# A change to a kernel

A Trainium2 kernel in Tile. Each change is traced through the code before it is run; then its result is given, and at the end why.

## The inputs

From the reference program:

~~~python
D_MODEL = 1024
BATCH = 1
SEQ = 128
DEPTH = 2
DEC_BATCH = 1
DEC_SEQ = 512
PAST_LEN = 128
GRID_W = 64
GROUP_W = D_MODEL // 4
HEAD_DIM = 64
DA_HEADS = GROUP_W // HEAD_DIM
DA_QK = HEAD_DIM // 2
DA_V = HEAD_DIM
MLA_HEADS = GROUP_W // HEAD_DIM
MLA_NOPE = HEAD_DIM
MLA_ROPE = HEAD_DIM // 2
MLA_V = HEAD_DIM
MLA_Q_LORA = GROUP_W
MLA_KV_LORA = GROUP_W // 2
NA_HEADS = GROUP_W // HEAD_DIM
NA_DIM = HEAD_DIM
NA_KR = 8
NA_KC = 16
CONV_CH = GROUP_W
CONV_W = 31
D_FF = 4 * D_MODEL
ROPE_BASE = 10000.0
QBLK = 128
EPS = 1e-6
N_MOD = 6
IN_SIZES = (2 * DA_HEADS * DA_QK, 2 * DA_HEADS * DA_QK, DA_HEADS * DA_V,
            MLA_Q_LORA, MLA_KV_LORA, MLA_ROPE,
            NA_HEADS * NA_DIM, NA_HEADS * NA_DIM, NA_HEADS * NA_DIM,
            2 * CONV_CH)
IN_COLS = sum(IN_SIZES)
IN_OFFSETS = tuple(int(o) for o in np.cumsum(IN_SIZES)[:-1])
MIX_OUT = DA_HEADS * DA_V + MLA_HEADS * MLA_V + NA_HEADS * NA_DIM + CONV_CH
~~~

The reference program's inputs, by name, type and shape:

~~~text
x_prompt: float32 [1, 128, 1024]
x_sample: float32 [1, 512, 1024]
c: float32 [1, 1024]
cache_da_k: float32 [1, 2, 4, 128, 64]
cache_da_v: float32 [1, 2, 4, 128, 64]
cache_mla_ckv: float32 [1, 2, 128, 128]
cache_mla_krope: float32 [1, 2, 128, 32]
cache_na_k: float32 [1, 2, 4, 128, 64]
cache_na_v: float32 [1, 2, 4, 128, 64]
c_ctx: float32 [1024]
w_mod: float32 [2, 1024, 6144]
b_mod: float32 [2, 6144]
g_norm_mix: float32 [2, 1024]
g_norm_ff: float32 [2, 1024]
w_in: float32 [2, 1024, 2464]
da_lambda_q1: float32 [2, 32]
da_lambda_k1: float32 [2, 32]
da_lambda_q2: float32 [2, 32]
da_lambda_k2: float32 [2, 32]
g_da_subln: float32 [2, 64]
g_mla_q: float32 [2, 256]
w_mla_qup: float32 [2, 256, 384]
g_mla_kv: float32 [2, 128]
w_mla_kvup: float32 [2, 128, 512]
na_rpb: float32 [2, 4, 15, 31]
conv_dw: float32 [2, 31, 256]
conv_b: float32 [2, 256]
conv_ln_g: float32 [2, 256]
conv_ln_b: float32 [2, 256]
w_out: float32 [2, 1024, 1024]
w_ff1: float32 [2, 1024, 4096]
w_ff2: float32 [2, 4096, 1024]
g_final: float32 [1024]
~~~

## The kernel

This version passes the check below. Parts that the changes do not touch are left out, as marked.

~~~python
import math
import numpy as np
import concourse.bass as bass
import concourse.tile as tile
from concourse import mybir
F32 = mybir.dt.float32
F32R = mybir.dt.float32r
AF = mybir.ActivationFunctionType
ALU = mybir.AluOpType
AX = mybir.AxisListType
L = 2
T = 640
NLAT = 512
KEYS = 768
EPS = 1e-6
HALF = ((0, 320), (320, 640))
TABLE_LN = "natural_log_exp_and_others"
# ... lines 18 to 20 left out
MLA_SCALE = 96 ** -0.5
# ... lines 22 to 24 left out
SH1, SC1, G1, SH2, SC2, G2 = range(6)
# ... lines 26 to 43 left out
END = object()
PROGRAM = "S0 mx0 | T2 ev2 ex0 sc1 | PV3 oc3 |".split()
class Builder:
    def __init__(self, tc, sb, ps, d):
# ... lines 48 to 50 left out
        self.gb = [ps.tile([128, 512], F32, name=f"g{i}") for i in range(2)]
        self.sb = [ps.tile([128, 1024], F32, name=f"s{i}") for i in range(3)]
        self.pti = self.fi = self.gi = self.si = self.ti = self.ei = self.oi = self.smi = 0
        self.bg, self.credit = [], 0
        self.x = self.F("x", 0, 8, T)
        rope = self.F("rope", 0, 2, 512)
        self.cosT, self.sinT = rope[:, 0], rope[:, 1]
        self.ident = self.F("ident", 0, 128)
        self.ones = self.F("ones", 0, 128)
        self.bones = self.F("bones", 0, 128)
        self.eps = self.F("eps", 0, 1)
        self.mods = self.F("mods", 0, 2, 2, 48)
        self.gs = self.F("gs", 0, 2, 2, 8)
        self.cb = self.F("c", 0, 2, 1024)
        self.acc = self.F("mla", 6144, T)
        self.rn = self.F("mla", 8704, T)
# ... lines 67 to 72 stand in the diff
    def _view(self, arena, at, shape):
        n = int(np.prod(shape))
        v = arena[:, at // 4:at // 4 + n]
# ... lines 76 to 80 left out
    def F(self, name, off, *shape):
        return self._view(self.fa, F_AT[name] + off, shape)
    def R(self, name, off, *shape):
# ... lines 84 to 90 stand in the diff
    def tmp(self, n=320):
        if n <= 320:
            self.ti += 1
            return self.F("tmp", 1280 * (self.ti % 4), n)
        self.ti = (self.ti // 2 + 1) * 2
# ... lines 96 to 101 stand in the diff
        self.smi += 1
        return self.F("sm", 16 * (self.smi % 16), n)
    def col(self, l, c, n=1):
        return self.F("cols", (l * NCOL + c) * 4, n)
    def mod(self, l, v, which):
        return self.mods[:, l, v, which * 8:which * 8 + 8]
    def split(self, hi, lo, src, lo_eng=None):
        nc = self.nc
        nc.scalar.copy(hi, src)
        (lo_eng or nc.gpsimd).tensor_tensor(out=lo, in0=src, in1=hi.bitcast(F32), op=ALU.subtract)
# ... lines 112 to 129 left out
    def w_get(self):
        n = self.w_n
        self.w_n += 1
        return self.w_hl(n)
    def w_done(self):
        self.w_cut()
# ... lines 136 to 140 left out
    def piece(self, ps, w, kt, cols, mv, t0, t1, m=128):
        for k in range(kt):
            self.mm3(ps, (w[0][:, k, cols:cols + m], w[1][:, k, cols:cols + m]),
                     (mv[0][:, k, t0:t1], mv[1][:, k, t0:t1]), k == 0, k == kt - 1)
# ... lines 145 to 150 left out
    def tick(self, ns=0, steps=1):
        for _ in range(steps):
            for ch in list(self.chains):
                if next(ch, END) is END:
                    self.chains.remove(ch)
        self.fill(ns)
    def finish_chains(self):
        while self.chains:
            self.tick()
    def drain(self, left=0):
        while len(self.bg) > left:
            self.bg.pop(0)[1]()
    def mod_load(self, l, j, slot, eng):
# ... lines 164 to 173 stand in the diff
        for v in range(2):
            nc.vector.tensor_tensor(out=self.mod(l, v, which), in0=self.mod(l, v, which),
                                    in1=self.col(l, C_BMOD + which * 8, 8), op=ALU.add)
    def mod_gain(self, l, site):
        nc = self.nc
        which, g = (SC1, C_GMIX) if site == 0 else (SC2, C_GFF)
        for v in range(2):
            nc.vector.scalar_tensor_tensor(out=self.gs[:, site, v], in0=self.mod(l, v, which), scalar=1.0,
                                           in1=self.col(l, g, 8), op0=ALU.add, op1=ALU.mult)
    def sumsq(self, m, h):
        nc = self.nc
        t0, t1 = HALF[h]
        acc = self.acc[:, t0:t1]
        if m == 0:
            nc.scalar.activation(acc, self.x[:, m, t0:t1], AF.Square)
        else:
            sq = self.tmp()
            nc.scalar.activation(sq, self.x[:, m, t0:t1], AF.Square)
            nc.gpsimd.tensor_tensor(out=acc, in0=acc, in1=sq, op=ALU.add)
    def rsq(self, out, src, scale):
        nc = self.nc
        p = src.shape[0]
        nc.scalar.activation(out, src, AF.Ln, bias=self.eps[:p], scale=scale)
        nc.scalar.activation(out, out, AF.Exp, scale=-0.5)
    def spans(self, h):
        t0, t1 = HALF[h]
        if t1 <= NLAT:
            return [(0, t0, t1)]
        return [(0, t0, NLAT), (1, NLAT, t1)]
# ... lines 203 to 209 stand in the diff
        return r
    def norm(self, l, site, h):
        nc = self.nc
        t0, t1 = HALF[h]
        r = self.rms_r(h)
        yield
        sh = SH1 if site == 0 else SH2
        prev = None
        def low(k, t):
            for v, a, b in self.spans(h):
                nc.vector.scalar_tensor_tensor(out=self.hl[:, k, a:b], in0=t[:, a - t0:b - t0],
                                               scalar=self.mod(l, v, sh)[:, k:k + 1],
                                               in1=self.hh[:, k, a:b].bitcast(F32), op0=ALU.add, op1=ALU.subtract)
        for k in range(8):
            t = self.tmp()
            for v, a, b in self.spans(h):
                u = t[:, a - t0:b - t0]
                nc.vector.scalar_tensor_tensor(out=u, in0=self.x[:, k, a:b], scalar=self.gs[:, site, v, k:k + 1],
                                               in1=r[:, a - t0:b - t0], op0=ALU.mult, op1=ALU.mult)
                nc.scalar.activation(self.hh[:, k, a:b], u, AF.Identity, bias=self.mod(l, v, sh)[:, k:k + 1])
            if prev:
                low(*prev)
            prev = (k, t)
            if k < 7:
                yield
        low(*prev)
    def resid(self, l, which, m, h, ps):
        nc = self.nc
        t0, _ = HALF[h]
# ... lines 239 to 264 left out
    def conv_finish(self, l, dst):
# ... lines 266 to 270 left out
        ps = [self.g(), self.g()]
        for b, (u0, u1, _) in enumerate(seq):
# ... lines 273 to 285 left out
        ps = [self.g(), self.g()]
        for b, (u0, u1, t0) in enumerate(seq):
            for c in range(2):
                nc.tensor.matmul(ps[b][:, 0:u1 - u0], self.ones, z[c][:, t0:t0 + u1 - u0], start=c == 0, stop=c == 1)
        for b, (u0, u1, t0) in enumerate(seq):
            self.rsq(r[:, t0:t0 + u1 - u0], ps[b][:, 0:u1 - u0], 1.0 / 256)
        yield
        for c in range(2):
            for u0, u1, t0 in seq:
                nc.vector.tensor_tensor(out=z[c][:, t0:t0 + u1 - u0], in0=y[c][:, u0:u1], in1=r[:, t0:t0 + u1 - u0],
                                        op=ALU.mult)
            nc.vector.tensor_scalar(out=z[c], in0=z[c], scalar1=lnh[:, 0, c:c + 1], scalar2=lnh[:, 1, c:c + 1],
                                    op0=ALU.mult, op1=ALU.add)
            yield
        nc.scalar.preload_act_table_set(TABLE_TANH)
# ... lines 301 to 306 stand in the diff
        yield
        for c in range(2):
            src = z[c][:, 0:512].rearrange("p (r w) -> p w r", r=8)
            hi, lo = (a[:, c, 0:512].rearrange("p (w r) -> p w r", r=8) for a in dst)
# ... lines 311 to 327 stand in the diff
        wv = tuple(a.rearrange("p (k c) -> p k c", c=128) for a in w)
        for h, (t0, t1) in enumerate(HALF):
            ps = self.g()
            self.piece(ps[0:m, 0:320], wv, 8, 0, (self.hh, self.hl), t0, t1, m)
            if h == 1:
                self.w_done()
            evac(h, ps)
            self.tick(3200 - busy)
    def conv_evac(self, l, c, part):
        nc = self.nc
        def evac(h, ps):
# ... lines 339 to 344 left out
            nl = min(t1, NLAT) - t0
# ... lines 346 to 353 left out
    def in_conv(self, l):
        nc = self.nc
        ws = [self.w_get(), self.w_get()]
        wv = [tuple(a.rearrange("p (k c) -> p k c", c=128) for a in w) for w in ws]
        evs = [self.conv_evac(l, 0, "b"), self.conv_evac(l, 0, "a")]
        for h, (t0, t1) in enumerate(HALF):
            for i in range(2):
                ps = self.g()
                self.piece(ps[:, 0:320], wv[i], 8, 0, (self.hh, self.hl), t0, t1)
                if h == 0 and i == 0:
                    for _ in self.norm(l, 0, 1):
                        pass
                    nc.scalar.preload_act_table_set(TABLE_TANH)
                if h == 1:
                    self.w_done()
# ... lines 369 to 371 left out
        nc.scalar.preload_act_table_set(TABLE_LN)
    def v(self, name):
        return self.A(0 if name == "na" else 6144, 6, 256)
    def in_v(self, l, name):
# ... lines 376 to 382 stand in the diff
            for j in range(5):
                for k in range(4):
                    kk = part * 4 + k
                    tk = slice(j * 128, j * 128 + 128)
                    self.mm3(acc[j], (self.hh[:, kk, tk], self.hl[:, kk, tk]), (wv[0][:, k], wv[1][:, k]),
                             kk == 0, kk == 7)
                if part == 1:
                    nc.scalar.copy(v[:, 5 if j == 4 else j], acc[j])
                self.tick(1000)
            self.w_done()
# ... lines 393 to 397 left out
    def na_evac(self, l, p, kind):
        nc = self.nc
        def evac(h, ps):
# ... lines 401 to 405 left out
            nl = min(t1, NLAT) - t0
# ... lines 407 to 411 left out
    def da_evac(self, l, p, kind):
        nc = self.nc
        def evac(h, ps):
            t0, t1 = HALF[h]
            dst = self.qk_q("da", p) if kind == "q" else self.qk_k("da", p)
            nl = min(t1, NLAT) - t0
            if t1 > NLAT:
                c0 = 512 if kind == "q" else 640
                nc.scalar.copy(dst[:, c0:c0 + 128], ps[:, nl:320])
                if kind == "k":
                    nc.sync.dma_start(self.d["dak"][l, :, p], dst[:, 640:768])
            self.rope(dst[:, t0:t0 + nl], ps[:, 0:nl], t0, nl)
# ... lines 424 to 430 stand in the diff
        for s in srcs:
            sq = self.tmp(n)
# ... lines 433 to 447 stand in the diff
        nc.sync.dma_start(ckv[:, 512:640], self.d["cckv"][l])
        nc.sync.dma_start(kr[64:96, 512:640], self.d["ckr"][l])
        def ev_q(i):
            def evac(h, ps):
                t0, t1 = HALF[h]
                nc.scalar.copy(qd[:, i, t0:t1], ps[:, 0:320])
            return evac
        def ev_kv(h, ps):
            t0, t1 = HALF[h]
            nl = min(t1, NLAT) - t0
            nc.scalar.copy(ckv[:, t0:t0 + nl], ps[:, 0:nl])
            if t1 > NLAT:
                nc.scalar.copy(ckv[:, 640:768], ps[:, nl:320])
        def ev_kr(h, ps):
            t0, t1 = HALF[h]
            nl = min(t1, NLAT) - t0
            if t1 > NLAT:
                nc.scalar.copy(kr[64:96, 640:768], ps[64:96, nl:320])
                nc.sync.dma_start(self.d["mkr"][l], kr[64:96, 640:768])
            self.rope(kr[64:96, t0:t0 + nl], ps[64:96, 0:nl], t0, nl, rows=slice(64, 96))
        def lora():
            for t0, t1 in HALF:
                yield from self.lora_norm([qd[:, 0, t0:t1], qd[:, 1, t0:t1]],
                                          [self.col(l, C_GQ), self.col(l, C_GQ + 1)], 1.0 / 256)
                yield
            for t0, t1 in ((0, 256), (256, 512), (640, 768)):
# ... lines 474 to 484 stand in the diff
    def turn_out(self, u):
        self.pti += 1
        n = u["nb"] * 128
        u["pt"] = self.A(12288 + 2560 * (self.pti % 2), n)
        self.nc.scalar.copy(u["pt"], u["t"][:, 0:n])
    def pv(self, u, p, vals):
        u["o"] = self.g()[:, 0:128]
        for b, v in enumerate(vals):
            self.nc.tensor.matmul(u["o"], v[:, p * 128:p * 128 + 128] if v.shape[1] > 128 else v, u["pt"][:, b * 128:b * 128 + 128],
                                  start=b == 0, stop=b == len(vals) - 1)
    def o_copy(self, u, h, i, row):
# ... lines 496 to 520 left out
    def na_unit(self, l, h, i, orow):
        nc = self.nc
        p, r0 = h // 2, 64 * (h % 2)
        rows = slice(r0, r0 + 64)
        q = self.qk_q("na", p)[rows, i * 128:i * 128 + 128]
        k = self.qk_k("na", p)[rows]
        v = self.v("na")
        nk = 128 if i == 4 else 384
# ... lines 529 to 535 stand in the diff
            nxt, prv = 128 * min(i + 1, 3), 128 * max(i, 1) - 64
            step = abs(prv - nxt)
            lo = min(nxt, prv)
            pair = k[:, lo:lo + 2 * step].rearrange("p (a b) -> p a b", b=step)[:, ::-1 if prv < nxt else 1, 0:64]
            nc.tensor.matmul(sl[:, 0:128], q, pair, start=True, stop=True)
            nc.tensor.matmul(sl[:, 128:256], q, k[:, i * 128:i * 128 + 128], start=True, stop=True)
            nc.tensor.matmul(sl[:, 256:384], q, k[:, 512:640], start=True, stop=True)
        def mx():
            m = u["m"] = self.small()
            if i == 4:
                nc.vector.tensor_reduce(out=m, in_=u["s_"], axis=AX.X, op=ALU.max, negate=True)
            else:
                kind = (0, 1, 1, 2)[i]
                nc.vector.tensor_tensor_reduce(out=u["s_"], in0=u["s_"], in1=self.na_bias(kind), scale=-1.0,
                                               scalar=3e38, op0=ALU.add, op1=ALU.min, accum_out=m)
                if i != 1 and h < 3:
# ... lines 552 to 559 stand in the diff
            "ev": lambda: self.turn_out(u),
            "PV": lambda: self.pv(u, p, [v[:, 5]] if i == 4 else [self.edge(p)[:, i], v[:, i], v[:, 4]]),
            "oc": lambda: self.o_split(u, h, i),
        }
    def mla_unit(self, l, h, i, orow):
        nc = self.nc
        q = self.mq[0:96, h, i * 128:i * 128 + 128]
        k = self.mk[0:96, h]
        v = self.v("na")
        nk = 128 if i == 4 else T
        u = {"nb": nk // 128}
        def S():
            sl = self.slot()
            u["s_"], u["t"] = sl[:, 0:nk], sl
            if i == 4:
                nc.tensor.matmul(sl[:, 0:128], q, k[:, 640:768], start=True, stop=True)
            else:
                nc.tensor.matmul(sl[:, 0:512], q, k[:, 0:512], start=True, stop=True)
                nc.tensor.matmul(sl[:, 512:640], q, k[:, 512:640], start=True, stop=True)
        def mx():
            m = u["m"] = self.small()
# ... lines 581 to 588 stand in the diff
            "ev": lambda: self.turn_out(u),
            "PV": lambda: self.pv(u, h // 2, [v[:, 5]] if i == 4 else [v[:, j] for j in range(5)]),
            "oc": lambda: self.o_split(u, h, i),
# ... lines 592 to 609 stand in the diff
            for b in range(4):
                to = slice(32 * b, 32 * b + 32)
                nc.sync.dma_start(sq[to], (qh, qh, ql, ql)[b][rows])
                nc.sync.dma_start(sk[to], (kh, kl, kh, kl)[b][rows])
    def da_unit(self, l, h, i, orow):
        nc = self.nc
        v = self.v("da")
        st = [self.stk(2 * (h % 2) + c) for c in range(2)]
        nk = 128 if i == 4 else T
        sq = self.F("sq", 40 * (h // 2 % 2), 5, 2)
        u = {"nb": nk // 128}
        def S():
            sl = [self.slot(), self.slot()]
            u["t"] = self.slot()
            u["s_"] = [a[:, 0:nk] for a in sl]
            for c in range(2):
                q, k = st[c][0][:, i * 128:i * 128 + 128], st[c][1]
                if i == 4:
                    nc.tensor.matmul(sl[c][:, 0:128], q, k[:, 640:768], start=True, stop=True)
                else:
                    nc.tensor.matmul(sl[c][:, 0:512], q, k[:, 0:512], start=True, stop=True)
                    nc.tensor.matmul(sl[c][:, 512:640], q, k[:, 512:640], start=True, stop=True)
        def mx():
            u["m"] = [self.small() for _ in range(2)]
            for c in range(2):
# ... lines 635 to 642 stand in the diff
            s = u["s"]
            r = self.small()
            nc.vector.reciprocal(r, s[:, 1:2])
            nc.vector.scalar_tensor_tensor(out=r, in0=r, scalar=self.F("lam", 4 * l, 1), in1=s[:, 0:1],
                                           op0=ALU.mult, op1=ALU.mult)
            e1, e2 = u["ee"]
            u["e"] = e1
            nc.vector.scalar_tensor_tensor(out=e1, in0=e2, scalar=r, in1=e1, op0=ALU.mult, op1=ALU.add)
            nc.gpsimd.tensor_scalar(out=sq[:, i, h % 2:h % 2 + 1], in0=s[:, 0:1], scalar1=s[:, 0:1], scalar2=64.0 * EPS,
                                    op0=ALU.mult, op1=ALU.mult)
        return {
            "S": S, "mx": mx, "ex": ex, "sc": sc, "T": lambda: self.turn(u),
            "ev": lambda: self.turn_out(u),
# ... lines 656 to 713 stand in the diff
        width = 128 * mt
        def one(wv, m, mm, h):
            t0, t1 = HALF[h]
            ps = self.g()
            for k in range(kt):
                a, b = mv[k // 2]
                self.mm3(ps[:, 0:320], (wv[0][:, k, mm * 128:mm * 128 + 128], wv[1][:, k, mm * 128:mm * 128 + 128]),
                         (a[:, k % 2, t0:t1], b[:, k % 2, t0:t1]), k == 0, k == kt - 1)
            return ps
        def after(m, h, ps):
            self.resid(l, G1, m, h, ps)
            if last:
                self.sumsq(m, h)
        if last:
            ws = [tuple(a.rearrange("p (k c) -> p k c", c=width) for a in self.w_get()) for _ in range(ngran)]
            for h in range(2):
                for gi, wv in enumerate(ws):
                    for mm in range(mt):
                        m = gi * mt + mm
                        ps = one(wv, m, mm, h)
                        if h == 1 and mm == mt - 1:
                            self.w_done()
                        after(m, h, ps)
                        yield
            return
        for gi in range(ngran):
            wv = tuple(a.rearrange("p (k c) -> p k c", c=width) for a in self.w_get())
            for mm in range(mt):
                for h in range(2):
                    m = gi * mt + mm
                    ps = one(wv, m, mm, h)
                    if mm == mt - 1 and h == 1:
# ... lines 746 to 778 stand in the diff
                ps = self.g()
                wc = slice(p * 128, p * 128 + 128)
                self.mm3(ps[:, 0:384], (w[0][:, wc], w[1][:, wc]), (cn[0][:, c0:c0 + 384], cn[1][:, c0:c0 + 384]), True, True)
                nc.scalar.copy(self.mk[0:64, 2 * p, c0:c0 + 384], ps[0:64, 0:384])
                nc.vector.tensor_copy(self.mk[0:64, 2 * p + 1, c0:c0 + 384], ps[64:128, 0:384])
                yield
        v = self.v("na")
        for j in range(6):
            ps = self.g()[:, 0:256]
            tk = slice(j * 128, j * 128 + 128)
            self.mm3(ps, (cn[0][:, tk], cn[1][:, tk]), (w[0][:, 256:512], w[1][:, 256:512]), True, True)
            if j == 5:
# ... lines 791 to 796 stand in the diff
        return self._view(self.hd, 0, (4, T)), self._view(self.hd, 10240, (4, T))
    def ff1_half(self, wv, c, m, h):
        t0, t1 = HALF[h]
        ps = self.g()
        self.piece(ps[:, 0:320], wv, 8, 0, (self.hh, self.hl), t0, t1)
        return ps
    def ff1_after(self, ps, c, m, h):
        nc = self.nc
        hi, lo = self.hid(c)
        t0, t1 = HALF[h]
# ... lines 807 to 812 left out
    def ff1(self, c, m):
        wv = tuple(a.rearrange("p (k c) -> p k c", c=128) for a in self.w_get())
# ... lines 815 to 832 left out
        t0, t1 = HALF[h]
        ps = self.g()
# ... lines 835 to 840 left out
    def ff2(self, l, c, q, last):
        wv = tuple(a.rearrange("p (k c) -> p k c", c=256) for a in self.w_get())
# ... lines 843 to 870 left out
    def silu_c(self):
        nc = self.nc
        half = self.F("mla", 0, 1024)
# ... lines 874 to 878 left out
    def start(self):
# ... lines 880 to 882 left out
        ring = [self.F("conv", 4096 * s, 1024) for s in range(8)]
        js = list(range(8, 16)) + list(range(0, 8))
        engs = [nc.sync, nc.scalar]
        for i in range(8):
            self.mod_load(0, js[i], ring[i], engs[i % 2])
        for l in range(L):
            nc.gpsimd.dma_start(self.F("cols", l * NCOL * 4, NCOL), d["cols"][l])
        for k in range(8):
            nc.gpsimd.dma_start(self.x[:, k], d["xT"][:, k])
# ... lines 892 to 897 stand in the diff
                self.mod_load(0, js[i + 8], ring[i % 8], nc.sync)
        nc.sync.dma_start(self.F("ones", 0, 256), d["cst"][:, 1152:1408])
        for _ in range(3):
            self.w_dma()
        nc.sync.dma_start(self.F("rope", 0, 1152), d["cst"][:, 0:1152])
# ... lines 903 to 923 left out
            nc.vector.tensor_scalar(out=self.F("gda", 4 * l, 1), in0=self.col(l, C_GSUB), scalar1=1.0 - init, scalar2=None,
                                    op0=ALU.mult)
    def mod_jobs(self, l, whichs, ring):
        js = [w * 8 + i for w in whichs for i in range(8)]
        n = len(ring)
        state = {"loaded": 0}
        def load():
            i = state["loaded"]
            if i < len(js):
                self.mod_load(l, js[i], ring[i % n], self.nc.sync)
                state["loaded"] += 1
        def job(i):
            if i == 0:
                for _ in range(n):
                    load()
            self.mod_dot(l, js[i], ring[i % n])
            load()
            if js[i] % 8 == 7:
                self.mod_bias(l, js[i] // 8)
                if js[i] // 8 == SC2:
                    self.mod_gain(l, 1)
        return [(2300, lambda i=i: job(i)) for i in range(len(js))]
    def mix(self, l):
        nc, d = self.nc, self.d
        dwh = self.F("dwh", 0, 62)
        nc.vector.tensor_scalar(out=dwh, in0=self.col(l, C_DW, 62), scalar1=0.5, scalar2=None, op0=ALU.mult)
        nc.vector.tensor_scalar(out=self.F("lnh", 0, 4), in0=self.col(l, C_LNG, 4), scalar1=0.5, scalar2=None, op0=ALU.mult)
        self.conv_zero()
        if l == 0:
            for _ in self.norm(l, 0, 0):
# ... lines 954 to 1011 stand in the diff
        if l == 0:
            self.bg = self.mod_jobs(l, [G2], ring) + self.bg
        for c in range(9):
            if c == 1:
                self.drain(min(later, len(self.bg)))
            for q in range(4):
# ... lines 1018 to 1023 left out
                if (c, q) == (8, 1):
                    self.drain()
                    nc.scalar.preload_act_table_set(TABLE_LN)
                    if l + 1 < L:
                        self.mod_gain(l + 1, 0)
                        chain = self.norm(l + 1, 0, 0)
# ... lines 1030 to 1032 left out
                    else:
                        chain = self.final(0)
# ... lines 1035 to 1037 left out
                        for _ in self.final(1):
                            pass
                    return
    def final(self, h):
        nc = self.nc
        gf = self.F("gfin", 0, 8)
        t0, t1 = HALF[h]
        r = self.rms_r(h)
        yield
        for k in range(8):
            nc.vector.scalar_tensor_tensor(out=self.x[:, k, t0:t1], in0=self.x[:, k, t0:t1], scalar=gf[:, k:k + 1],
# ... lines 1049 to 1066 stand in the diff
            for l in range(L):
                with self.tc.tile_pool(name=f"att{l}", bufs=1) as pool:
                    self.at = pool.tile([128, OVER // 4], F32, name=f"at{l}")
                    self.mix(l)
                with self.tc.tile_pool(name=f"ff{l}", bufs=1) as pool:
                    self.hd = pool.tile([128, OVER // 4], F32R, name=f"hd{l}")
                    self.ff(l)
_INS = {
    "xT": (128, 8, T), "cc": (2, 1024), "wg": (L, NGRAN, 128, 1024), "wmod": (L, 48, 128, 1024), "cols": (L, 128, NCOL),
# ... lines 1076 to 1082 left out
def _constants():
    tok = np.arange(NLAT)
    pos = np.stack([tok % 8, tok // 8]).astype(np.float32)
# ... lines 1086 to 1091 left out
    return np.concatenate([np.tile(cos, (4, 1)), np.tile(sin, (4, 1)), np.eye(128), np.ones((128, 128)), blk],
                          axis=1).astype(np.float32)
# ... lines 1094 to 1110 left out
def _layout(a):
# ... lines 1112 to 1116 left out
    for l in range(L):
# ... lines 1118 to 1120 left out
        def gran(w):
            k, n = w.shape
            g.append(w.reshape(k // 128, 128, n).transpose(1, 0, 2).reshape(128, -1))
# ... lines 1124 to 1139 left out
        mt(off[3], 0)
        mt(off[3], 1)
        mt(off[4], 0)
# ... lines 1143 to 1153 stand in the diff
        f1, f2 = a["w_ff1"][l], a["w_ff2"][l]
        for c in range(9):
            for q in range(4):
                if c < 8:
                    m = c * 4 + q
                    gran(f1[:, m * 128:m * 128 + 128])
                if c > 0:
                    gran(f2[(c - 1) * 512:c * 512, q * 256:q * 256 + 256])
        assert len(g) == NGRAN
        for i, t in enumerate(g):
# ... lines 1164 to 1179 left out
def kernel(**inputs):
# ... lines 1181 to 1191 left out
    with tile.TileContext(nc) as tc:
        with tc.tile_pool(name="sb", bufs=1) as sb, \
                tc.tile_pool(name="ps", bufs=1, space=bass.MemoryType.PSUM) as ps:
# ... lines 1195 to 1205 left out
~~~

## The check

Each version is built for the chip and then run in the instruction-level simulator with its race detector on. The run must end, and the outputs must be finite and agree with the reference within bounds. A version can fail by a data race, a semaphore race, a deadlock, NaN or inf, wrong values, a read of memory that it has not written, or a refusal by the build. The simulator fills memory that was never written with NaN and refuses most reads of bytes that still belong to an earlier tile. Tile gives a tile its slot at its first write; tiles of one tag take their slots in the order in which the code first writes them, while other ready work may be reordered; a deadlock over slots is found when the kernel is built.

## Change 1, to the kernel above

~~~diff
--- before.py
+++ after.py
@@ -67,6 +67,8 @@
         self.hh = self.R("h", 0, 8, T)
         self.hl = self.R("h", 20480, 8, T)
         self.chains = []
+        self.ring = self.gb + self.sb
+        self.junk = None
         self.w_n = 0
         self.w_split = self.w_load = 0
         self.ng = L * NGRAN
@@ -84,7 +86,7 @@
         return self._view(self.ra, R_AT[name] + off, shape)
     def g(self):
         self.gi += 1
-        return self.gb[self.gi % 2]
+        return self.ring[self.gi % len(self.ring)]
     def slot(self):
         self.si += 1
         return self.sb[self.si % 3]
@@ -96,6 +98,9 @@
         t = self.F("tmp", 1280 * (self.ti % 4), n)
         self.ti += 1
         return t
+    def etile(self, n):
+        self.ei += 1
+        return self.F("e", 2560 * (self.ei % 5), n)
     def A(self, off, *shape):
         return self._view(self.at, off, shape)
     def small(self, n=1):
@@ -164,10 +169,9 @@
         eng.dma_start(slot, self.d["wmod"][l, j])
     def mod_dot(self, l, j, slot):
         nc = self.nc
-        junk = self.F("e", 0, 1024)
         for v in range(2):
             nc.vector.tensor_tensor_reduce(
-                out=junk, in0=slot, in1=self.cb[:, v], scale=1.0, scalar=0.0,
+                out=self.junk, in0=slot, in1=self.cb[:, v], scale=1.0, scalar=0.0,
                 op0=ALU.mult, op1=ALU.add, accum_out=self.mods[:, l, v, j:j + 1])
     def mod_bias(self, l, which):
         nc = self.nc
@@ -203,7 +207,7 @@
     def rms_r(self, h):
         nc = self.nc
         t0, t1 = HALF[h]
-        ps = self.slot()[:, 0:320]
+        ps = self.g()[:, 0:320]
         nc.tensor.matmul(ps, self.ones, self.acc[:, t0:t1], start=True, stop=True)
         r = self.rn[:, t0:t1]
         self.rsq(r, ps, 1.0 / 1024)
@@ -301,6 +305,7 @@
         th = [self.conv_y(c)[:, 0:T] for c in range(2)]
         for c in range(2):
             nc.scalar.activation(th[c], z[c], AF.Tanh)
+        nc.scalar.preload_act_table_set(TABLE_LN)
         yield
         for c in range(2):
             nc.vector.scalar_tensor_tensor(out=z[c], in0=th[c], scalar=1.0, in1=z[c], op0=ALU.add, op1=ALU.mult)
@@ -311,17 +316,12 @@
             self.split(hi, lo, src)
             self.split(dst[0][:, c, 512:640], dst[1][:, c, 512:640], z[c][:, 512:640])
             yield
-    def rope(self, dst, src, t0, n, scale=1.0, rows=slice(0, 128)):
+    def rope(self, dst, src, t0, n, rows=slice(0, 128)):
         nc = self.nc
         sh = self.tmp(n)[rows]
         nc.vector.stream_shuffle(sh, src, SHUF)
-        nc.vector.scalar_tensor_tensor(out=dst, in0=src, scalar=scale, in1=self.cosT[rows, t0:t0 + n],
-                                       op0=ALU.mult, op1=ALU.mult)
-        if scale == 1.0:
-            nc.gpsimd.tensor_tensor(out=sh, in0=sh, in1=self.sinT[rows, t0:t0 + n], op=ALU.mult)
-        else:
-            nc.vector.scalar_tensor_tensor(out=sh, in0=sh, scalar=scale, in1=self.sinT[rows, t0:t0 + n],
-                                           op0=ALU.mult, op1=ALU.mult)
+        nc.vector.tensor_tensor(out=dst, in0=src, in1=self.cosT[rows, t0:t0 + n], op=ALU.mult)
+        nc.gpsimd.tensor_tensor(out=sh, in0=sh, in1=self.sinT[rows, t0:t0 + n], op=ALU.mult)
         nc.gpsimd.tensor_tensor(out=dst, in0=dst, in1=sh, op=ALU.add)
     def mtile(self, evac, m=128, busy=500):
         w = self.w_get()
@@ -376,7 +376,7 @@
         nc = self.nc
         v = self.v(name)
         nc.sync.dma_start(v[:, 4], self.d[f"c{name}v"][l])
-        acc = [self.slot()[:, 0:256] for _ in range(3)] + [self.g()[:, 0:256] for _ in range(2)]
+        acc = [self.g()[:, 0:256] for _ in range(5)]
         for part in range(2):
             w = self.w_get()
             wv = tuple(a.rearrange("p (k c) -> p k c", c=256) for a in w)
@@ -424,7 +424,7 @@
         return evac
     def mla_raw(self):
         return self.F("mla", 0, 2, T), self.F("mla", 5120, KEYS), self.F("mla", 8192, KEYS)
-    def lora_norm(self, srcs, gains, scale, after=None):
+    def lora_norm(self, srcs, gains, scale):
         nc = self.nc
         n = srcs[0].shape[1]
         sqs = []
@@ -433,15 +433,13 @@
             nc.scalar.activation(sq, s, AF.Square)
             sqs.append(sq)
         yield
-        ps = self.slot()[:, 0:n]
+        ps = self.g()[:, 0:n]
         for i, sq in enumerate(sqs):
             nc.tensor.matmul(ps, self.ones, sq, start=i == 0, stop=i == len(srcs) - 1)
         r = self.tmp(n)
         self.rsq(r, ps, scale)
         for s, g in zip(srcs, gains):
             nc.vector.scalar_tensor_tensor(out=s, in0=s, scalar=g, in1=r, op0=ALU.mult, op1=ALU.mult)
-        if after:
-            after()
     def in_mla(self, l):
         nc = self.nc
         qd, ckv, kr = self.mla_raw()
@@ -474,11 +472,14 @@
                 yield from self.lora_norm([ckv[:, t0:t1]], [self.col(l, C_GKV)], 1.0 / 128)
                 yield
             nc.sync.dma_start(self.d["mckv"][l], ckv[:, 640:768])
+            self.split(*self.mla_cn(), ckv)
+            yield
+            yield from self.conv_finish(l, (self.R("oa", 0, 2, T), self.R("oa", 5120, 2, T)))
         self.mtile(ev_q(0))
         self.mtile(ev_q(1))
         self.mtile(ev_kv)
-        self.chains.append(lora())
         self.mtile(ev_kr, m=96)
+        return lora()
     def turn(self, u):
         for b in range(u["nb"]):
             self.nc.tensor.transpose(u["t"][:, b * 128:b * 128 + 128], u["e"][:, b * 128:b * 128 + 128], self.ident)
@@ -529,7 +530,7 @@
         u = {"nb": nk // 128}
         def S():
             sl = self.slot()
-            u["s_"], u["t"] = sl[:, 0:nk], sl[:, 512:1024]
+            u["s_"], u["t"] = sl[:, 0:nk], sl[:, 640:1024]
             if i == 4:
                 nc.tensor.matmul(sl[:, 0:128], q, k[:, 640:768], start=True, stop=True)
                 return
@@ -552,8 +553,7 @@
                     self.na_bias_load(l, h + 1, kind)
         def ex():
             s = u["s"] = self.small()
-            u["e"] = self.F("e", 1536 * (self.ei % 4), nk)
-            self.ei += 1
+            u["e"] = self.F("e", 1536 * ((h * 5 + i) % 4), nk)
             nc.scalar.activation(u["e"], u["s_"], AF.Exp, bias=u["m"], scale=1.0 if i == 4 else -1.0, accum_out=s)
         return {
             "S": S, "mx": mx, "ex": ex, "sc": lambda: self.softmax_row(u), "T": lambda: self.turn(u),
@@ -581,8 +581,7 @@
             nc.vector.tensor_reduce(out=m, in_=u["s_"], axis=AX.X, op=ALU.max, negate=True)
         def ex():
             s = u["s"] = self.small()
-            u["e"] = self.F("e", 2560 * (self.ei % 4), nk)
-            self.ei += 1
+            u["e"] = self.etile(nk)
             nc.scalar.activation(u["e"], u["s_"], AF.Exp, bias=u["m"], accum_out=s)
         return {
             "S": S, "mx": mx, "ex": ex, "sc": lambda: self.softmax_row(u), "T": lambda: self.turn(u),
@@ -592,18 +591,20 @@
         }
     def stk(self, mm):
         return self.R("h", 5632 * mm, T), self.R("h", 5632 * mm + 2560, KEYS)
-    def da_hl(self):
+    def da_hl(self, p):
+        if p == 0:
+            return [self.R("oa", 0, T), self.R("oa", 2560, T), self.R("oa", 5120, KEYS), self.R("ob", 7168, KEYS)]
         return [self.R("h", 22528 + o, n) for o, n in ((0, T), (2560, T), (5120, KEYS), (8192, KEYS))]
     def da_cut(self, p):
         nc = self.nc
-        qh, ql, kh, kl = self.da_hl()
+        qh, ql, kh, kl = self.da_hl(p)
         q, k = self.qk_q("da", p), self.qk_k("da", p)
         nc.scalar.activation(qh, q, AF.Copy, scale=DA_SCALE)
         nc.vector.scalar_tensor_tensor(out=ql, in0=q, scalar=DA_SCALE, in1=qh.bitcast(F32), op0=ALU.mult, op1=ALU.subtract)
         self.split(kh, kl, k)
-    def da_stack(self, par):
-        nc = self.nc
-        qh, ql, kh, kl = (a.bitcast(F32) for a in self.da_hl())
+    def da_stack(self, p, par):
+        nc = self.nc
+        qh, ql, kh, kl = (a.bitcast(F32) for a in self.da_hl(p))
         for mm in (2 * par, 2 * par + 1):
             rows = slice(32 * mm, 32 * mm + 32)
             sq, sk = (a.bitcast(F32) for a in self.stk(mm))
@@ -635,8 +636,7 @@
                 nc.vector.tensor_reduce(out=u["m"][c], in_=u["s_"][c], axis=AX.X, op=ALU.max, negate=True)
         def ex():
             s = u["s"] = self.small(2)
-            u["ee"] = [self.F("e", 2560 * (self.ei % 3), nk), self.F("e", 7680 + 2560 * (self.ei % 2), nk)]
-            self.ei += 1
+            u["ee"] = [self.etile(nk), self.etile(nk)]
             for c in range(2):
                 nc.scalar.activation(u["ee"][c], u["s_"][c], AF.Exp, bias=u["m"][c], accum_out=s[:, c:c + 1])
         def sc():
@@ -656,58 +656,55 @@
             "PV": lambda: self.pv(u, h // 2, [v[:, 5]] if i == 4 else [v[:, j] for j in range(5)]),
             "oc": lambda: self.o_copy(u, h, i, orow),
         }
-    def pipeline(self, l, make, finish, hooks):
-        order = [(h, i) for h in range(4) for i in range(5)]
+    def pipeline(self, l, hooks):
+        self.ei = 2
+        order = [(self.na_unit, h, i) for h in range(4) for i in range(5)]
+        order += [(self.da_unit, h, i) for h in range(4) for i in range(5)]
+        order += [(self.mla_unit, h, i) for i in range(5) for h in range(4)]
+        rows = [self.F("conv", 6144 + 2560 * p, T) for p in range(2)]
         n = len(order)
-        units, rows = [], {}
+        units = []
         depth = max(int(p[-1]) for p in PROGRAM if p != "|")
         for t in range(n + depth):
             if t < n:
-                h, i = order[t]
-                rows[h // 2] = self.F("conv", 6144 + 2560 * (h // 2), T)
+                make, h, i = order[t]
                 units.append(make(l, h, i, rows[h // 2]))
             for p in PROGRAM:
                 if p == "|":
-                    yield
+                    yield t
                     continue
                 stage, x = p[:-1], t - int(p[-1])
                 if not 0 <= x < n:
                     continue
                 units[x][stage]()
-                if stage == "oc" and finish:
-                    h, i = order[x]
-                    if h % 2 == 1 and i == 4:
-                        self.chains.append(finish(h // 2, rows[h // 2]))
+                make, h, i = order[x]
+                if stage == "oc" and make == self.da_unit and h % 2 == 1 and i == 4:
+                    self.chains.append(self.da_finish(l, h // 2, rows[h // 2]))
             if t in hooks:
                 hooks[t]()
-    def da_finish(self, l):
-        nc = self.nc
-        def finish(p, row):
-            o = (self.R("oa", 0, 2, T), self.R("oa", 5120, 2, T))
-            sq = self.F("conv", 0, T)
-            nc.scalar.activation(sq, row, AF.Square)
-            eb = self.F("conv", 2560, T)
-            src = self.F("sq", 40 * (p % 2), 10)
-            nc.gpsimd.tensor_copy(eb.rearrange("p (a b) -> p a b", b=64), src.unsqueeze(2).to_broadcast([128, 10, 64]))
-            yield
-            yield
-            r = sq
-            for t0, t1 in ((0, 512), (512, 640)):
-                ps = self.g()
-                nc.tensor.matmul(ps[:, 0:t1 - t0], self.bones, sq[:, t0:t1], start=True, stop=False)
-                for t in range(t0, t1, 128):
-                    nc.tensor.matmul(ps[:, t - t0:t - t0 + 128], eb[:, t:t + 128], self.ident, start=False, stop=t + 128 == t1)
-                rr = r[:, t0:t1]
-                nc.scalar.activation(rr, ps[:, 0:t1 - t0], AF.Ln, scale=1.0 / 64)
-                nc.scalar.activation(rr, rr, AF.Exp, scale=-0.5)
-            yield
-            nc.vector.scalar_tensor_tensor(out=row, in0=row, scalar=self.F("gda", 4 * l, 1), in1=r,
-                                           op0=ALU.mult, op1=ALU.mult)
-            yield
-            self.split(o[0][:, p], o[1][:, p], row)
-            self.da_done = p
-            yield
-        return finish
+    def da_finish(self, l, p, row):
+        nc = self.nc
+        o = (self.R("oa", 0, 2, T), self.R("oa", 5120, 2, T))
+        sq = self.F("conv", 0, T)
+        nc.scalar.activation(sq, row, AF.Square)
+        eb = self.F("conv", 2560, T)
+        src = self.F("sq", 40 * p, 10)
+        nc.gpsimd.tensor_copy(eb.rearrange("p (a b) -> p a b", b=64), src.unsqueeze(2).to_broadcast([128, 10, 64]))
+        yield
+        yield
+        for t0, t1 in ((0, 512), (512, 640)):
+            ps = self.g()
+            nc.tensor.matmul(ps[:, 0:t1 - t0], self.bones, sq[:, t0:t1], start=True, stop=False)
+            for t in range(t0, t1, 128):
+                nc.tensor.matmul(ps[:, t - t0:t - t0 + 128], eb[:, t:t + 128], self.ident, start=False, stop=t + 128 == t1)
+            r = sq[:, t0:t1]
+            nc.scalar.activation(r, ps[:, 0:t1 - t0], AF.Ln, scale=1.0 / 64)
+            nc.scalar.activation(r, r, AF.Exp, scale=-0.5)
+        yield
+        nc.vector.scalar_tensor_tensor(out=row, in0=row, scalar=self.F("gda", 4 * l, 1), in1=sq,
+                                       op0=ALU.mult, op1=ALU.mult)
+        yield
+        self.split(o[0][:, p], o[1][:, p], row)
     def out_pieces(self, l, regs, ngran, mt, last=False):
         kt = 2 * len(regs)
         mv = [(self.R(r, 0, 2, T), self.R(r, 5120, 2, T)) for r in regs]
@@ -746,33 +743,15 @@
                         self.w_done()
                     after(m, h, ps)
                     yield
-    def mla_up(self, l):
-        nc = self.nc
-        qd, ckv, kr = self.mla_raw()
-        qn = (self.R("ob", 0, 2, T), self.R("ob", 5120, 2, T))
-        cn = (self.R("h", 22528, KEYS), self.R("h", 25600, KEYS))
-        self.mq = self.F("na", 0, 4, T)
+    def mla_cn(self):
+        return self.R("h", 33792, KEYS), self.R("h", 36864, KEYS)
+    def kv_up(self, l):
+        nc = self.nc
+        cn = self.mla_cn()
+        kr = self.mla_raw()[2]
         self.mk = self.F("na", 10240, 4, KEYS)
-        for i in range(2):
-            self.split(qn[0][:, i], qn[1][:, i], qd[:, i])
-        w = self.w_get()
-        wv = tuple(a[:, 0:768].rearrange("p (k c) -> p k c", c=384) for a in w)
-        for h in range(4):
-            for half, (t0, t1) in enumerate(HALF):
-                ps = self.g()
-                self.piece(ps[0:96, 0:320], wv, 2, h * 96, qn, t0, t1, 96)
-                if h == 3 and half == 1:
-                    self.w_done()
-                nl = min(t1, NLAT) - t0
-                nc.scalar.activation(self.mq[0:64, h, t0:t1], ps[0:64, 0:320], AF.Copy, scale=MLA_SCALE)
-                if t1 > NLAT:
-                    nc.scalar.activation(self.mq[64:96, h, NLAT:T], ps[64:96, nl:320], AF.Copy, scale=MLA_SCALE)
-                self.rope(self.mq[64:96, h, t0:t0 + nl], ps[64:96, 0:nl], t0, nl, MLA_SCALE, slice(64, 96))
-                yield
-        self.split(cn[0], cn[1], ckv)
         for h in range(4):
             nc.sync.dma_start(self.mk[64:96, h], kr[64:96])
-        yield
         w = self.w_get()
         for p in range(2):
             for c0 in (0, 384):
@@ -791,6 +770,34 @@
                 self.w_done()
             nc.scalar.copy(v[:, j], ps)
             yield
+    def q_up(self, l):
+        nc = self.nc
+        qd = self.mla_raw()[0]
+        qn = (self.R("ob", 0, 2, T), self.R("ob", 5120, 2, T))
+        self.mq = self.F("na", 0, 4, T)
+        for i in range(2):
+            self.split(qn[0][:, i], qn[1][:, i], qd[:, i])
+        yield
+        w = self.w_get()
+        wv = tuple(a[:, 0:768].rearrange("p (k c) -> p k c", c=384) for a in w)
+        rot = self.tmp(T)
+        for m in (2, 0, 1):
+            for h, (t0, t1) in enumerate(HALF):
+                ps = self.g()
+                self.piece(ps[:, 0:320], wv, 2, m * 128, qn, t0, t1)
+                if m == 1 and h == 1:
+                    self.w_done()
+                if m == 2:
+                    nc.scalar.activation(rot[:, t0:t1], ps[:, 0:320], AF.Copy, scale=MLA_SCALE)
+                else:
+                    nc.scalar.activation(self.mq[0:64, 2 * m, t0:t1], ps[0:64, 0:320], AF.Copy, scale=MLA_SCALE)
+                    nc.vector.tensor_scalar(out=self.mq[0:64, 2 * m + 1, t0:t1], in0=ps[64:128, 0:320], scalar1=MLA_SCALE,
+                                            scalar2=None, op0=ALU.mult)
+                yield
+            if m == 2:
+                self.rope(rot[:, 0:NLAT], rot[:, 0:NLAT], 0, NLAT)
+                for h in range(4):
+                    nc.sync.dma_start(self.mq[64:96, h], rot[32 * h:32 * h + 32])
     def hid(self, c):
         if c % 2:
             return self.R("oa", 0, 4, T), self.R("ob", 0, 4, T)
@@ -892,6 +899,7 @@
         nc.vector.memset(self.eps, EPS)
         self.silu_c()
         nc.scalar.preload_act_table_set(TABLE_LN)
+        self.junk = self.F("e", 0, 1024)
         for i in range(16):
             self.mod_dot(0, js[i], ring[i % 8])
             if i + 8 < 16:
@@ -954,58 +962,68 @@
                 pass
         self.in_conv(l)
         if l == 0:
-            ring = [self.F("da", 4096 * s, 1024) for s in range(4)]
-            jobs = self.mod_jobs(0, [G1, SH2, SC2], ring)
-            self.bg = jobs + self.bg
-            nconv = len(self.bg) - len(jobs)
+            self.junk = self.A(12288, 1024)
+            self.bg = self.mod_jobs(0, [G1, SC2], [self.F("e", 4096 * s, 1024) for s in range(3)]) + self.bg
         self.in_v(l, "na")
         for p in range(2):
             nc.sync.dma_start(self.qk_k("na", p)[:, 512:640], d["cnak"][l, :, p])
             self.mtile(self.na_evac(l, p, "q"))
             self.mtile(self.na_evac(l, p, "k"))
         self.in_v(l, "da")
-        if l == 0:
-            self.drain(nconv)
         for p in range(2):
             nc.sync.dma_start(self.qk_k("da", p)[:, 512:640], d["cdak"][l, :, p])
             self.mtile(self.da_evac(l, p, "q"))
             self.mtile(self.da_evac(l, p, "k"))
-        self.in_mla(l)
+        self.da_cut(0)
+        self.chains.append(self.in_mla(l))
         self.drain()
-        self.finish_chains()
-        oa = (self.R("oa", 0, 2, T), self.R("oa", 5120, 2, T))
         for kind in range(3):
             self.na_bias_load(l, 0, kind)
         self.edge_load(0)
         self.edge_load(1)
-        self.da_cut(0)
-        self.da_stack(0)
-        self.da_stack(1)
-        self.chains.append(self.conv_finish(l, oa))
-        for _ in self.pipeline(l, self.na_unit, None, {}):
-            self.tick()
-        self.finish_chains()
-        def main_da():
-            yield from self.out_pieces(l, ["oa", "ob"], 4, 2)
-            yield from self.mla_up(l)
-        side = self.pipeline(l, self.da_unit, self.da_finish(l), {
-            1: lambda: self.da_cut(1), 7: lambda: self.da_stack(0), 12: lambda: self.da_stack(1)})
-        self.weave(main_da(), 35, side, 69)
-        self.finish_chains()
-        side = self.pipeline(l, self.mla_unit, None, {})
-        self.weave(self.out_pieces(l, ["oa"], 2, 4), 16, side, 69)
-        self.finish_chains()
-        chain = None
-        for i, _ in enumerate(self.out_pieces(l, ["ob"], 2, 4, last=True)):
-            if i == 8:
-                chain = self.norm(l, 1, 0)
-            if chain is not None:
-                next(chain, None)
-                next(chain, None)
-        for _ in chain:
+        self.da_stack(0, 0)
+        self.da_stack(0, 1)
+        self.ring = self.gb
+        last = self.out_pieces(l, ["ob"], 2, 4, last=True)
+        def main():
+            for _ in range(8):
+                next(last)
+                yield
+        plan = [(23, 26, self.kv_up(l), 10), (26, 33, self.out_pieces(l, ["oa", "ob"], 4, 2), 16), (33, 39, self.q_up(l), 7),
+                (44, 54, self.out_pieces(l, ["oa"], 2, 4), 16), (55, 63, main(), 8)]
+        hooks = {4: lambda: self.da_cut(1), 28: lambda: self.da_stack(1, 0), 33: lambda: self.da_stack(1, 1)}
+        if l == 0:
+            def mods():
+                self.junk = self.F("mla", 0, 1024)
+                self.bg = self.mod_jobs(0, [SH2], [self.F("conv", 4096 * s, 1024) for s in range(2)])
+            hooks[46] = mods
+        done, pos = 0, 0
+        for t in self.pipeline(l, hooks):
+            pos = pos + 1 if plan and t >= plan[0][0] else 0
+            if pos:
+                t0, t1, gen, n = plan[0]
+                if pos == 1 and t0 == 44:
+                    self.finish_chains()
+                while done < n and done * (t1 - t0) * 3 < pos * n:
+                    next(gen)
+                    done += 1
+                if done == n:
+                    for _ in gen:
+                        pass
+                    plan.pop(0)
+                    done = pos = 0
+            self.tick(1200)
+        self.drain()
+        norm = self.norm(l, 1, 0)
+        for _ in last:
+            next(norm, None)
+            next(norm, None)
+        for _ in norm:
             pass
+        self.ring = self.gb + self.sb
     def ff(self, l):
         nc = self.nc
+        self.junk = self.F("e", 0, 1024)
         ring = [self.F("conv", 4096 * i, 1024) for i in range(5)]
         self.bg = self.mod_jobs(l + 1, range(6), ring) if l + 1 < L else []
         later = len(self.bg)
@@ -1049,18 +1067,6 @@
                                            in1=r, op0=ALU.mult, op1=ALU.mult)
             (nc.sync if k % 2 else nc.scalar).dma_start(self.d["y"][:, k, t0:t1], self.x[:, k, t0:t1])
             yield
-    def weave(self, main, nmain, side, nside):
-        a = b = 0
-        while main or side:
-            if main and (not side or a * nside <= b * nmain):
-                if next(main, END) is END:
-                    main = None
-                a += 1
-            else:
-                if next(side, END) is END:
-                    side = None
-                b += 1
-            self.tick()
     def run(self):
         with self.tc.manual_schedule():
             self.start()
@@ -1143,11 +1149,11 @@
         gran(np.tile(win[:, off[5]:off[5] + 32], (1, 4)))
         wo = a["w_out"][l]
         cn = np.concatenate([wo[768:1024], wo[512:768]], axis=0)
+        gran(a["w_mla_kvup"][l].reshape(128, 4, 2, 64).transpose(0, 2, 1, 3).reshape(128, 512))
         for q in range(4):
             gran(cn[:, q * 256:q * 256 + 256])
-        gran(a["w_mla_qup"][l])
-        up = a["w_mla_kvup"][l].reshape(128, 4, 2, 64).transpose(0, 2, 1, 3).reshape(128, 512)
-        gran(up)
+        qup = a["w_mla_qup"][l].reshape(256, 4, 96)
+        gran(np.concatenate([qup[:, :, 0:64].reshape(256, 256), qup[:, :, 64:96].reshape(256, 128)], axis=1))
         for base in (0, 256):
             for q in range(2):
                 gran(wo[base:base + 256, q * 512:q * 512 + 512])
~~~

### Trace

1. The hunks in diff order.
 - `__init__`: adds `self.ring = self.gb + self.sb`, five PSUM tiles, and `junk`.
 - `g()` rotates over `ring`.
 - `etile`: five 2560-byte places in "e".
 - `mod_dot` writes `self.junk`.
 - `rms_r`, `in_v`, `lora_norm`: `slot()` becomes `g()`.
 - `conv_finish`: reloads TABLE_LN after Tanh.
 - `rope`: loses its scale.
 - `in_mla`: returns `lora()`, now ending with the `cn` split and `conv_finish`.
 - `na_unit`: `t` moves to columns 640:1024; its "e" place comes from h and i. `mla_unit`, `da_unit`: `etile`.
 - `da_hl(p)`: for p=0 in "oa" and "ob".
 - `pipeline`: 60 units in one run. `da_finish` takes `p` and `row` itself and loses its inner `finish`.
 - `mla_up` splits into `kv_up` and `q_up`. `mix` gets plan and hooks; `weave` goes; two granules move in `_layout`.

2. PSUM at the NA to DA seam. An NA unit takes one slot, a DA unit three. Does the S of unit 20 destroy NA unit 18, whose T runs at t=20? The DA scores fill columns 0:640 of two slots. Unit 18 transposes 3*128 = 384 columns into 640:1024, which is disjoint. Unit 18's scores were read by `ex0` at t=18. The transposes share the second bank with score columns 512:640, but, as the Trainium skill states, a first-matmul flag clears bits and not data. Unit 20's scores are finished, one start-and-stop matmul per range. Same-bank accesses of two engines inside one tile are ordered by Tile.

3. DA to MLA seam. DA units keep the same slots a, b, c, with c for transposes. MLA unit 40 takes a, 41 takes b, 42 takes c. DA units 38 and 39 transpose into c at t=40 and 41; unit 42 writes c at t=42. Unit 40's T runs at t=42, and unit 43 reuses a at t=43. No live value is lost.

4. "e" places. `self.ei = 2`, so unit 20 takes 3 and 4 (bytes 7680 to 12800), and unit 21 takes 0 and 1. NA units 18 and 19 hold indices 2 and 3, bytes 3072 to 6144. Unit 19 is transposed at t=21 before `ex0` of unit 21, by `T2 ev2 ex0 sc1`. In the DA part four places are live at most, of five. The end, 12800, is the old end 7680+2560+2560.

5. The five-tile ring in `in_v`: `acc` takes all five and holds them over `self.tick(1000)`. Does a tick call `g()`? The printed mod jobs use no PSUM, and `in_mla`'s chain is appended only after both `in_v`. The conv jobs are left out; the old `acc` also held both `gb` tiles there.

6. "h" and "oa". The stacks end at 16896+2560+3072 = 22528; `da_hl(1)` ends at 33792; `mla_cn` is 33792 to 39936, inside 40960. `da_hl(0)` uses oa 0 to 8192 and ob 7168 to 10240; both `da_stack(0, ...)` calls are issued before the first pipeline tick, hence before `conv_finish` writes oa and NA writes ob. Whether the bias or edge tables sit in those bytes is not printed.

7. Chain timing. `lora` needs 4 + 6 + 1 steps to the `cn` split, at three ticks per t, so about t=4; `conv_finish` follows with well over forty ticks before t=23. `kv_up` starts at t=23, after the PV of NA unit 19 at t=22, so overwriting `v("na")` and the "na" arena is safe. It yields 4+6 = 10 and reaches 10 at pos 9, t=25.

8. `out_pieces(["oa","ob"])`, 16 steps in 21 ticks, ends at pos 20, t=32. `da_finish(0)` is appended after unit 29's `oc` at t=32 and writes oa some ticks later. `q_up` writes qn over ob from t=33. Both come after the last reads. The hooks also fit: stack (1,0) at 28 lies between unit 24's S and unit 30; stack (1,1) at 33 lies between 29 and 35.

9. `q_up` yields 1+6 = 7, reached at pos 16 of 18, t=38; MLA's first S is at t=40. `rot = self.tmp(T)` takes a pair of places and `rope` with n=512 takes the other pair, since `(ti // 2 + 1) * 2` advances by a pair. Can another `tmp` user hit `rot` between yields? `da_finish` and the printed DA stages take none; `o_copy` is left out. In-place rope is sound: the shuffle copies src before dst is written. Head h's rotary rows are 32h to 32h+32, matching `qup[:, :, 64:96].reshape(256, 128)`, and the DMA carries them to 64:96. The DVE write from ps[64:128] to partitions 0:64 has one PSUM tensor input.

10. Granules: the layout gives kvup, four cn, qup, two oa, two ob. The plan consumes 1, 4, 1, 2, 2 in that order. `out_pieces(["oa"])` starts with `finish_chains()` at t=44, after unit 39's `oc` at 42, so DA's output is complete.

11. `main` at t=55 takes tokens 0 to 320, needing i up to 2, units to 51, whose `oc` is at t=54. Its 8 steps end at pos 22, t=62; the run's last t is 62, so the plan empties. The remaining eight pieces follow the loop. `norm(l,1,0)` starts only after half 0's `sumsq` is complete.

12. Modulations. G1 and SC2 use a ring in "e" 0 to 12288 and junk at A 12288 to 16384, under the `pt` end 17408; `drain()` precedes the pipeline. SH2 at t=46 uses conv 0 to 8192, whose rows died by the chain finish at 44, and junk in mla 0 to 4096 after `qd` was read. `acc` begins at 6144. The `drain()` before `norm` completes SH2.

13. Weighing: no fault follows from the printed lines. The riskiest access is NA's late transpose beside DA scores, closed by `sl[:, 640:1024]`. What remains open are placements in left-out lines: bias, edge and conv buffers. The forecast is a pass.

Verdict before the run: it passes the check (chance of passing: 75 in 100).

### Result

The version passed the check.

## Why change 1 passed

A near version produced NaN or inf:

~~~text
NonfiniteError: fa_61 has 1 nonfinite elements, 0.78125%
~~~

From that version to this one:

~~~diff
--- before.py
+++ after.py
@@ -531,5 +531,5 @@
         def S():
             sl = self.slot()
-            u["s_"], u["t"] = sl[:, 0:nk], sl[:, 512:1024]
+            u["s_"], u["t"] = sl[:, 0:nk], sl[:, 640:1024]
             if i == 4:
                 nc.tensor.matmul(sl[:, 0:128], q, k[:, 640:768], start=True, stop=True)
~~~

The riskiest place is the seam between NA and DA units, now that one pipeline runs both. Call the slot of NA unit 18 (h 3, i 3) A, and that of unit 19 B. DA unit 20 takes the third slot and then A for its scores, columns 0:640, and B for its transposes.

At t=20 the order is `S0 mx0 | T2 ev2 ex0`: unit 20's scores and maximum come first, then unit 18's three transposes into A, then unit 20's Exp. With `sl[:, 640:1024]` the transposes fill 640:1024 and miss the scores.

In the near version, `sl[:, 512:1024]` put them in 512:896, over score columns 512:640. The Exp then read unit 18's transposed exponentials there, with a bias from the maximum taken over all 640 scores before the overwrite. A row whose maximum lies far below zero can overflow; a row whose lost maximum lies far above all that remains can sum to zero, and its reciprocal is then infinite. The message counts one element, 0.78125% or 1 in 128, so the tensor it names holds 128 elements: it fits one value per row, such as a row's sum or its reciprocal, and not the 640-column exponentials. It names neither pair nor stage, so which of the two happened is not shown.

The rule comes from the code: issue order decides which value stands there, and ordering accesses does not preserve an overwritten score. In the earlier kernel the NA pipeline ended before DA's began, and NA scores stop at column 384.

On a chip. No chip run of this version is shown, and a pass in the simulator leaves that open.

The trace in hindsight. Step 2 decided it: 3*128 = 384 columns in 640:1024, beside scores in 0:640, and step 13 named that line as the one that matters. Neither step said that `ex0` follows `T2`, which is what makes an overlap fatal; step 4 used that order, but only for the places in "e". One detail of step 1 is false: only the kvup granule moves in `_layout`, while qup still follows the four cn granules and has its columns regrouped. The recounts hold: 10 steps by pos 9, 16 by pos 20, 7 by pos 16, 8 by pos 22. Steps 5, 6 and 9 left open the conv jobs, the bias and edge places, and `o_copy`'s use of `tmp`; the pass settles these for the simulator.

To carry over. When separate pipelines are joined over one rotating set of PSUM slots, check at each seam whether a late stage of the old unit type writes columns that the new type has filled but not yet finished reading.
